# A change to a kernel

A Trainium2 kernel in raw Bass. Each change is traced through the code before it is run; then its result is given, and at the end why.

## The inputs

From the reference program:

~~~python
D_MODEL = 1024
BATCH = 1
SEQ = 256
DEPTH = 1
NSA_HEADS = 8
NSA_KV_GROUPS = 2
NSA_GROUP = NSA_HEADS // NSA_KV_GROUPS
NSA_HEAD_DIM = 64
ROPE_DIM = NSA_HEAD_DIM // 4
ROPE_THETA = 500000.0
CMP_BLOCK = 32
CMP_STRIDE = 16
CMP_HIDDEN = 256
SLC_BLOCK = 64
SLC_TOPK = 16
WINDOW = 512
Q_BLOCK = 128
RET_HEADS = 4
RET_QK_DIM = 128
RET_V_DIM = 256
RET_CHUNK = 128
RET_ROPE_THETA = 10000.0
D_FF = 2816
CONV_WIDTH = 3
EPS = 1e-6
NEG = -1e30
NSA_Q_W = NSA_HEADS * NSA_HEAD_DIM
NSA_KV_W = NSA_KV_GROUPS * NSA_HEAD_DIM
RET_QK_W = RET_HEADS * RET_QK_DIM
RET_V_W = RET_HEADS * RET_V_DIM
IN_SPLITS = (NSA_Q_W, 6 * NSA_KV_W, 3 * NSA_HEADS, RET_QK_W, RET_QK_W, RET_V_W, RET_V_W, 2 * D_MODEL)
IN_PROJ_W = sum(IN_SPLITS)
DEPTH_2 = 2
N_HEADS_A = 8
D_COMP_A = 32
D_V_A = 2 * D_COMP_A
WIDTH_A = N_HEADS_A * D_V_A
ROPE_DIMS = D_COMP_A // 4
WIDTH_B = 512
CONV_WIDTH_2 = 31
N_GROUPS_C = 4
GROUP_C = 128
WIDTH_C = N_GROUPS_C * GROUP_C
N_BRANCH = 3
def setup_inputs(seed=0):
    out = dict(first_inputs(seed))
    for name, value in second_inputs(seed + 1).items():
        if name != "x":
            out[name + "_2"] = value
    return out
def setup_inputs(seed=0):
    import zlib
    import numpy as np
    out = dict(_drawn_inputs(seed))
    spreads = {}
    factors = {'cmp_pe_k': 8.0,
     'cmp_pe_v': 8.0,
     'ret_gn_w': 6.322,
     'norm_ffn_w': 2.777,
     'ffn_conv_b': 4.691,
     'qnorm_g_2': 5.899,
     'knorm_g_2': 6.627,
     'lambda_q1_2': 8.0,
     'lambda_q2_2': 5.48,
     'subln_g_2': 6.386,
     'conv_b_2': 3.434,
     'conv_ln_g_2': 5.611,
     'conv_ln_b_2': 6.351,
     'b_gate_2': 8.0,
     'norm2_g_2': 3.185}
    for name, (base, spread) in spreads.items():
        noise = np.random.default_rng([zlib.crc32(name.encode()), seed]).standard_normal(out[name].shape)
        drawn = base * np.exp(spread * noise) if base else spread * noise
        out[name] = jnp.asarray(drawn.astype(out[name].dtype))
    for name, factor in factors.items():
        out[name] = (out[name] * factor).astype(out[name].dtype)
    return out
~~~

## The kernel

This version passes the check below. Parts that the changes do not touch are left out, as marked.

~~~python
import math
from contextlib import ExitStack
import numpy as np
import concourse.bass as bass
from concourse import mybir
F32 = mybir.dt.float32
R32 = mybir.dt.float32r
BF16 = mybir.dt.bfloat16
ALU = mybir.AluOpType
ACT = mybir.ActivationFunctionType
AXX = mybir.AxisListType.X
D = 1024
S = 256
EPS = 1e-6
NEG = -1e30
FF = 2816
NFT = FF // 128
CW = 2048
NRAW, NHI, AHEAD = 6, 4, 3
def cols(*spans):
    return [c for a, n in spans for c in range(a, a + n)]
def chunk_plan():
    plan, units = [], {}
    def wide(unit, name, layer, cs, nk, per):
        units[unit] = list(range(len(plan), len(plan) + -(-nk // per)))
        for k in range(0, nk, per):
            plan.append((name, layer, cs, k, per))
    def in1(unit, a, n):
        wide(unit, "w_in", 0, cols((a, n)), 8, 4)
    wide("q", "w_in", 0, cols(*[(64 * h, 64) for h in (0, 4, 1, 5, 2, 6, 3, 7)]), 8, 4)
    in1("kv1", 512, 512)
    in1("kv2", 1024, 280)
    in1("qr", 1304, 512)
    wide("cmpk", "cmp_w1_k", 0, cols((0, 256)), 16, 8)
    wide("cmpv", "cmp_w1_v", 0, cols((0, 256)), 16, 8)
    for n, unit in enumerate(("kr", "vr0", "vr1", "sg0", "sg1")):
        in1(unit, 1816 + 512 * n, 512)
    for n in range(4):
        in1(f"gm{n}", 4376 + 512 * n, 512)
    for f in range(2):
        wide(f"ya{f}", "w_nsa_branch", 0, cols((512 * f, 512)), 4, 4)
    for f in range(2):
        wide(f"yb{f}", "w_ret_branch", 0, cols((512 * f, 512)), 8, 4)
    for f in range(2):
        wide(f"mo{f}", "w_mix_out", 0, cols((512 * f, 512)), 8, 4)
    for f in range(NFT):
        wide(f"up0_{f}", "w_ffn_up", 0, cols((128 * f, 128), (FF + 128 * f, 128)), 8, 8)
    wide("dn0", "w_ffn_down", 0, cols((0, 1024)), NFT, 2)
    for l in range(2):
        qk = [64 * (4 * g + j) + 32 * c + d for g in range(2) for c in range(2) for j in range(4) for d in range(32)]
        wide(f"k{l}", "w_in_2", l, [512 + c for c in qk], 8, 4)
        wide(f"q{l}", "w_in_2", l, qk, 8, 4)
        for f in range(4):
            wide(f"glu{l}_{f}", "w_in_2", l, cols((1536 + 128 * f, 128), (2048 + 128 * f, 128)), 8, 8)
        wide(f"xf{l}", "w_in_2", l, cols((2560, 512)), 8, 4)
        wide(f"v{l}", "w_in_2", l, cols((1024, 512)), 8, 4)
        for n in GATES:
            wide(f"g{l}_{n}", "w_gate_2", l, cols((512 * n, 512)), 8, 4)
        for n in "cab":
            for f in range(2):
                wide(f"p{n}{l}_{f}", f"w_proj_{n}_2", l, cols((512 * f, 512)), 4, 4)
        for f in range(2):
            wide(f"out{l}_{f}", "w_out_2", l, cols((512 * f, 512)), 8, 4)
        for f in range(NFT):
            wide(f"up{l + 1}_{f}", "w_ffn_in_2", l, cols((128 * f, 128), (FF + 128 * f, 128)), 8, 8)
        for c in range(NFT // 2):
            halves = cols((512, 512), (0, 512)) if c in SEVEN else cols((0, 1024))
            units.setdefault(f"dn{l + 1}", []).append(len(plan))
            plan.append(("w_ffn_out_2", l, halves, 2 * c, 2))
            if c in SEVEN:
                plan.append((None, l, range(1024), 2 * c, 2))
    return plan, units
SEVEN = (1, 3, 5, 7)
GATES = (4, 5, 0, 1, 2, 3)
SEEDED = {f"g{l}_{n}" for l in range(2) for n in GATES}
SMALL = [
    ("ident", 128), ("mhalf", 16), ("gain0", 8), ("ropen", 64), ("ones", 128), ("madd", 32), ("m01", 32), ("bm", 8),
    ("w2k", 256), ("w2v", 128), ("pe", 32), ("fconv", 4 * 2 * NFT),
    ("gcol", 24), ("lam", 256), ("qkg", 128), ("subg", 128), ("cw", 248), ("cvec", 24), ("rope4", 32),
]
NEARLY = 216
SOFF, _n = {}, 0
for _name, _w in SMALL:
    SOFF[_name] = (_n, _w)
    _n += _w
NSMALL = _n
SEMAPHORES = (
    "pe_weights", "pe_turned", "pe_small", "act_hi", "act_out", "act_small", "dve_lo", "pool_lo", "dve_out", "dve_small",
    "pool_small", "d_raw0", "d_raw1", "d_raw2", "d_raw3", "d_raw4", "d_raw5", "d_x0", "d_x1", "d_small", "d_small2", "d_gain",
# ... lines 90 to 96 stand in the diff
        return self
    activation = tensor_tensor = tensor_scalar = scalar_tensor_tensor = tensor_reduce = tensor_copy = call
    reciprocal = bn_stats = bn_aggr = memset = affine_select = matmul = transpose = dma_start = call
    then_inc = wait_ge = call
class Engine:
    def __init__(self, op):
        self.op, self.passed = op, {}
    def wait_ge(self, sem, value):
        if self.passed.get(sem, 0) < value:
            self.passed[sem] = value
            self.op.wait_ge(SEM.get(sem), value)
SEM = {}
class Count:
    def __init__(self, known):
        self.known, self.value, self.now = known, {}, dict.fromkeys(SEMAPHORES, 0)
    def at(self, sem, *names, by=1):
        self.now[sem] += by
        self.name(sem, *names)
        return SEM.get(sem), by
    def name(self, sem, *names):
        for n in names:
            assert n not in self.value, n
            self.value[n] = sem, self.now[sem]
    def on(self, *name):
        return ("d_out", 0) if self.known is None else self.known[name]
    def mine(self, sem):
        return sem, self.now[sem]
class Banks:
    def __init__(self, known):
        self.known, self.ring, self.of, self.holds = known, [0, 1, 2, 3], {}, [None] * 8
    def take(self, name):
        b = self.ring.pop(0)
        self.ring.append(b)
        return b, self.fix(name, b)
    def fix(self, name, b):
        before, self.holds[b], self.of[name] = self.holds[b], name, b
        return before
    def keep(self, name, b):
        self.ring.remove(b)
        self.of[name], self.holds[b] = self.holds[b], name
    def give_back(self, b):
        self.ring.append(b)
    def find(self, name):
        return 0 if self.known is None else self.known[name]
def run(g):
    for _ in g:
        pass
def chain(*gs):
    for g in gs:
        yield from g
def steps(g, n):
    for _ in range(n):
        next(g, None)
def weave(front, back, n=1):
    for m in front:
        steps(back, n if m is None else m)
def behind(tt, place):
    if place < 3:
        return (2, (3, 1, 1)[place])[tt]
    return (2, int(place < 13))[tt]
def bc(ap, shape, ax):
    return ap.unsqueeze(ax).to_broadcast(shape)
def half(n):
    return slice(n * 512, n * 512 + 512)
def tok(tt):
    return slice(tt * 128, tt * 128 + 128)
def late_groups(tt, h):
    return [(4, 2, 7), (6, 2, 4)] if tt and h else [(4 * h, 4, 4 + 2 * tt + h)]
def sum_units(u):
    return ("mo0", "mo1") if u == "mo" else (f"{u}_0", f"{u}_1")
def rows_steps(u):
    chunks = UNITS[u]
    if u in SEEDED:
        for tt in range(2):
            for c, i in enumerate(chunks):
                for k in range(4):
# ... lines 173 to 207 left out
def place(nc, ctx):
    t = Tiles()
    base = 16640
    def at(name, kb, shape, dt=F32):
        n = int(np.prod(shape[1:])) * (2 if dt == BF16 else 4)
        assert base + int(kb * 1024) + n <= 229344, name
        return nc.alloc_sbuf_tensor_at(name, shape, dt, offset=base + int(kb * 1024))
    t.raw = [at(f"raw{i}", 8 * i, [128, CW]) for i in range(NRAW)]
# ... lines 216 to 220 left out
    t.gain = at("gain", 104, [128, D])
# ... lines 222 to 291 left out
    t.qst = at("qst", p + 24, [128, 8, 2, S], R32)
    t.v2 = [at(f"v2{i}", z + 8 + 2 * i, [128, 512]) for i in range(2)]
    t.gp = at("gp", z + 12, [128, 4, 288])
    y = z + 16.5
    t.qn = [at(f"qn{i}", y + (0, 2, 6, 8)[i], [128, 512]) for i in range(4)]
    t.sq = at("sq", y + 4, [128, 512])
    t.qh, t.ql = (at(n, y + a, [128, 4, S], R32) for n, a in (("qh", 6), ("ql", 20)))
    t.xf = [at(f"xf{i}", p + 40 + 2 * i, [128, 512]) for i in range(2)]
    t.T12 = [at(f"T12{i}", y + 10 + 2 * i, [128, S]) for i in range(2)]
    t.csT = at("csT", y + 14, [128, 2, S])
    t.cdT = at("cdT", y + 18, [128, 3, 128])
    t.E2 = [at(f"E2{i}", y + 2 * i, [128, S]) for i in range(2)]
    t.W2 = [at(f"W2{i}", y + 4 + i, [128, S]) for i in range(2)]
    t.WT = [at(f"WT{i}", y + 6 + 2 * i, [128, 2, S]) for i in range(2)]
    t.o2 = at("o2", y + 10, [128, 2, 512])
    t.csq = at("csq", y + 14, [128, 4, S])
    t.cv = at("cv", y + 20, [128, 4, S])
    t.mh.append(at("mh2", z, [128, 8, S], R32))
    t.ml.append(at("ml2", z + 8, [128, 8, S], R32))
    t.mg.append(at("mg2", z + 16, [128, 2, 2, 512]))
    t.osq = at("osq", y, [128, D])
    t.psum = ctx.enter_context(nc.psum_tensor("ps", [128, 8, 512], F32))
    t.ps = [t.psum[:, i, :] for i in range(8)]
    t.pb, t.sc, t.tp, t.ob = t.ps[0:4], t.ps[4:6], t.ps[6], t.ps[7]
    return t
def small(t, name):
    a, n = SOFF[name]
    return t.sm[:, a:a + n]
def weights(i, tile):
    kk = PLAN[i][4]
    return tile[:, 0:width(i)].rearrange("p (k n) -> p k n", k=kk)
NORMS = {"n0": ("in", None), "n1": ("mo", None), "n3": ("dn0", 3), "n4": ("out0", None),
         "n5": ("dn1", 5), "n6": ("out1", None)}
LATE = ("n1", "n4", "n6")
def sp_program(sp, t, ev, d):
    at, on = ev.at, ev.on
    offs = [0]
    for i in range(len(PLAN)):
        offs.append(offs[-1] + (0 if i in SUMS else 128 * width(i)))
    def load(sem, dst, src, *names):
        sp.op.dma_start(dst, src).then_inc(*at(sem, *names, by=16))
    def load_raw(i):
        if i >= NRAW:
            sp.wait_ge(*on("used", i - NRAW))
        src = d["in_w"][offs[i]:offs[i + 1]].rearrange("(p n) -> p n", p=128)
        if i < 3:
            for k in range(4):
                load(f"d_{('first', 'second', 'third')[i]}{k}", t.raw[i][:, half(k)], src[:, half(k)], ("raw", i, k))
            return
        load(f"d_raw{i % NRAW}", t.raw[i % NRAW][:, 0:width(i)], src, ("raw", i))
    def row(i):
        return d["in_rows"][i:i + 1, :].to_broadcast([128, D])
    def stack_k(l):
        for tt in range(2):
            sp.wait_ge(*on("free", ("k", l, "T", tt)))
        sp.wait_ge(*on("k rest zero", l))
        for j in range(4):
            for r, src in enumerate((t.kh, t.kh, t.kl)):
                load("d_k", t.kst[32 * r:32 * r + 32, j, :, :].bitcast(F32), src[32 * j:32 * j + 32, :, :].bitcast(F32),
                     *([("k stack", l)] * (j + r == 5)))
    def stack_q(l):
        for tt in range(2):
            sp.wait_ge(*on("free", ("q", l, "T", tt)))
        for j in range(4):
            for r, src in enumerate((t.qh, t.ql, t.qh)):
                load(f"d_q{j}", t.qst[32 * r:32 * r + 32, j:8:4, :, :].rearrange("p g c s -> p g (c s)").bitcast(F32),
                     src[32 * j:32 * j + 32, :, :].rearrange("p (g c) s -> p g (c s)", g=2).bitcast(F32),
                     *([("q stack", l, j)] * (r == 2)))
    def bias(l, j):
        n = GATES[j]
        load(f"d_bias{j % 2}", t.gain[:, half(j % 2)],
             d["in_bias"][l:l + 1, 512 * n:512 * n + 512].to_broadcast([128, 512]), ("gate bias", l, n))
    load("d_x0", t.x[:, 0, :], d["in_x"][0:128, :], ("x", "in", 0, 0), ("x", "in", 0, 1))
    load("d_small", t.sm[:, 0:NEARLY], d["in_small"][:, 0:NEARLY], ("small",))
    for i in range(len(PLAN)):
        if i == 1:
            load("d_x1", t.x[:, 1, :], d["in_x"][128:256, :], ("x", "in", 1, 0), ("x", "in", 1, 1))
        if i == 12:
            load("d_gain", t.gain[:, :], row(NORMS["n3"][1]), ("gain", "n3"))
        if i == 6:
            load("d_small2", t.sm[:, NEARLY:NSMALL], d["in_small"][:, NEARLY:NSMALL], ("small2",))
        if i == UNITS["up1_0"][0]:
            sp.wait_ge(*on("xn", "n3", 1, 1))
            load("d_gain", t.gain[:, :], row(NORMS["n5"][1]), ("gain", "n5"))
        if i == 8:
            sp.wait_ge(*on("squares", "n0", 1))
            load("d_dec", t.dec[:, :, :], d["in_dec"], ("dec",))
            load("d_ctab", t.ctab[:, :, :], d["in_ctab"], ("ctab",))
        if i == 30:
            sp.wait_ge(*on("pv", 15))
            load("d_gnw", t.gnw[:, :], row(7), ("gnw",))
        if i == 45:
            sp.wait_ge(*on("up starts", 0, "pe"))
            load("d_gf", t.gain_f[:, :], row(2), ("gain", "f3"))
        for l in range(2):
            if i == UNITS[f"xf{l}"][0]:
                sp.wait_ge(*on("q ends", l, "pe"))
                load("d_cs", t.csT[:, :, :], d["in_cs"], ("cs", l))
                load("d_cd", t.cdT[:, :, :], d["in_cd"], ("cd", l))
            if i == UNITS[f"v{l}"][0]:
                sp.wait_ge(*on("xn", ("n3", "n5")[l], 1, 1))
                bias(l, 0)
                bias(l, 1)
            for j in range(2, 6):
                if i == UNITS[f"g{l}_{GATES[j]}"][0]:
                    sp.wait_ge(*on("seeded", f"g{l}_{GATES[j - 2]}", 1))
                    bias(l, j)
            if i == UNITS[f"g{l}_{GATES[0]}"][1]:
                stack_k(l)
            if i == UNITS[f"g{l}_{GATES[1]}"][1]:
                stack_q(l)
        if i not in SUMS:
            load_raw(i)
    for tt, h in ((0, 0), (0, 1), (1, 0)):
        sp.wait_ge(*on("x", "dn2", tt, h))
        load("d_out", d["out"][tok(tt), half(h)], t.x[:, tt, half(h)])
    for piece in range(2):
        sp.wait_ge(*on("x", "dn2", 1, 1, piece))
        col = slice(512 + 256 * piece, 768 + 256 * piece)
        load("d_out", d["out"][tok(1), col], t.x[:, 1, col])
    sp.wait_ge(*ev.mine("d_out"))
def pe_program(pe, t, ev, pb):
    at, on = ev.at, ev.on
    ident = small(t, "ident")
    w2 = [small(t, n).rearrange("p (h d) -> p h d", h=2) for n in ("w2k", "w2v")]
    def take_bank(name):
        b, before = pb.take(name)
        if before:
            pe.wait_ge(*on("free", before))
        return b
    def signalled(ins, names, sem="pe_weights"):
        if names:
            ins.then_inc(*at(sem, *names))
    def mul3(o, sh, sl, mh, ml, start, stop, names=()):
        pe.op.matmul(o, sh, mh, start=start, stop=False, skip_group_check=True)
        pe.op.matmul(o, sh, ml, start=False, stop=False, skip_group_check=True)
        signalled(pe.op.matmul(o, sl, mh, start=False, stop=stop, skip_group_check=True), names)
    def product(o, a, b, start=True, stop=True, names=()):
        signalled(pe.op.matmul(o, a, b, start=start, stop=stop, skip_group_check=True), names, "pe_small")
    def fixed_bank(name, b):
        before = pb.fix(name, b)
        if before:
            pe.wait_ge(*on("free", before))
        return b
    def turned(name, after, src, n, b=None):
        b = take_bank(name) if b is None else fixed_bank(name, b)
        for w in after:
            pe.wait_ge(*on(*w))
        for j in range(n):
            ins = pe.op.transpose(t.ps[b][:, j * 128:j * 128 + 128], src[:, j * 128:j * 128 + 128], ident)
        ins.then_inc(*at("pe_turned", name))
    def rows(u, hi, lo, data=()):
        for w in data:
            pe.wait_ge(*on(*w))
        b, last = {}, 4 * len(UNITS[u]) - 1
        for what, i, k, kg, tt in rows_steps(u):
            if what == "mul":
# ... lines 449 to 458 left out
                mul3(t.pb[b[tt]][:, 0:n], hi[:, kg, tok(tt)], lo[:, kg, tok(tt)], wh[:, k, :], wl[:, k, :],
# ... lines 460 to 462 left out
    def feats(u, hi, lo, nk, data=None):
# ... lines 464 to 467 left out
        for p in range(pairs):
            for k in range(nk):
# ... lines 470 to 474 left out
                for f in range(2):
                    o = t.pb[b][:, f * S:f * S + S]
# ... lines 477 to 485 left out
    def short_rows(u, hi, lo):
# ... lines 487 to 489 left out
        for tt in range(2):
            b = take_bank((u, tt))
            for k in range(4):
                mul3(t.pb[b][:, :], hi[:, k, tok(tt)], lo[:, k, tok(tt)], wh[:, k, :], wl[:, k, :], k == 0, k == 3,
# ... lines 494 to 523 left out
    def heads_turned(name, src, nblk, after, banks=None):
# ... lines 525 to 549 left out
    def first_rows(tt, kind, *ks):
        for kg in ks:
# ... lines 552 to 563 left out
            signalled(pe.op.matmul(t.pb[first[tt]][:, :], a, w, start=kind == "uppers" and kg == 0, stop=bool(ends),
# ... lines 565 to 848 left out
    def ffn(n, norm, after):
        ev.name("pe_turned", ("up starts", n, "pe"))
# ... lines 851 to 926 left out
    def layer(l, norm):
# ... lines 928 to 944 left out
        ev.name("pe_weights", ("q ends", l, "pe"))
        pb.keep(("conv", l), 3)
# ... lines 947 to 1029 left out
        ev.name("pe_turned", ("attention ends", l, "pe"))
        pb.give_back(3)
        for f in range(2):
            run(rows(f"pa{l}_{f}", t.ath, t.atl, [("free", (("at", l), tt, 0)) for tt in range(2)]))
        run(rows(f"pb{l}_0", t.cvh, t.cvl, [("cv split", l)]))
        g = rows(f"pb{l}_1", t.cvh, t.cvl)
# ... lines 1036 to 1043 left out
def act_program(act, t, ev, pb):
    at, on = ev.at, ev.on
    st = t.st
    def bank(name):
        return t.ps[pb.find(name)]
    upto = [0]
    def first_splits(i, *ks):
        for k in ks:
            act.wait_ge(*on("raw", i, k))
            act.op.activation(t.whi[i][:, half(k)], t.raw[i][:, half(k)], ACT.Copy).then_inc(
                *at("act_hi", ("hi", i, k), *([("hi", i)] if k == 3 else [])))
        upto[0] = i + 1
    def splits(last):
        while upto[0] <= min(last, len(PLAN) - 1):
            i = upto[0]
            upto[0] += 1
            act.wait_ge(*on("raw", i))
# ... lines 1061 to 1063 left out
            act.op.activation(t.whi[i % NHI][:, c], t.raw[i % NRAW][:, c], ACT.Copy).then_inc(
# ... lines 1065 to 1083 left out
        act.op.activation(dst, src, ACT.Copy, scale=scale).then_inc(*at("act_out", ("free", name)))
    def copied_rows(u, dst, after=(), scale=None):
# ... lines 1086 to 1103 left out
    def norm_squares(norm, tt, after=(), halves=(0, 1)):
# ... lines 1105 to 1112 left out
    def pair_squares(tt):
        act.wait_ge(*ev.mine("act_small"))
# ... lines 1115 to 1259 left out
    def value_out(u, dst, after, scale=None):
# ... lines 1261 to 1265 left out
        after = [("kr", "rot", tt) for tt in range(2)] if n == 0 else [("pv", 15)]
# ... lines 1267 to 1276 left out
    def retention():
        for n in range(14):
            if n == 2:
                act.wait_ge(*on("free", ("sg1", 0)))
                act.wait_ge(*on("free", ("sg0", 0)))
                act.wait_ge(*ev.mine("act_out"))
# ... lines 1283 to 1286 left out
    act.wait_ge(*ev.mine("act_out"))
# ... lines 1288 to 1389 left out
    def layer(l, norm):
# ... lines 1391 to 1431 left out
        def sigmoids(k):
            for n in waiting[:k]:
                act.wait_ge(*ev.mine("act_out"))
# ... lines 1435 to 1438 left out
        def seed(k):
# ... lines 1440 to 1443 left out
            act.op.activation(bank(name)[:, :], t.gain[:, half((k - 3) // 2 % 2)], ACT.Copy).then_inc(
# ... lines 1445 to 1456 left out
                    seed(k)
                if tt and done and not now:
                    sigmoids(6)
            return out
        def fourier():
            for g in range(5):
                if g < 4:
                    act.wait_ge(*on("fourier 1", l, g))
                    if g >= 2:
                        act.wait_ge(*on("fourier 2", l, g - 2))
                    act.op.activation(t.T12[g % 2][:, :], t.sc[g % 2][:, 0:S], ACT.Copy).then_inc(
                        *at("act_out", ("T12", l, g)))
                if 1 <= g < 4:
                    seed(2 + g)
                if g >= 1:
                    upper(("fr hi", l, g - 1), t.frh[:, g - 1, :], (t.ob, t.tp)[(g - 1) % 2][:, 0:256], ("fourier 2", l, g - 1))
                yield 0
        lw = st[:, 128:160].rearrange("p (h t c) -> p h t c", h=8, t=2)
        nm = st[:, 160:192].rearrange("p (h t c) -> p h t c", h=8, t=2)
        def attention():
            yield
            for u in range(20):
                if 0 <= u - 2 < 16 and u % 2:
                    hd = (u - 2) // 2
                    act.wait_ge(*on("W2T", l, u - 2))
                    if hd >= 2:
                        act.wait_ge(*on("pv2", l, hd - 2))
                    else:
                        act.wait_ge(*on("q stack", l, 3))
                    act.op.activation(t.WT[hd % 2][:, :, :], t.tp[:, :].rearrange("p (k s) -> p k s", k=2),
                                      ACT.Copy).then_inc(*at("act_out", ("WT", l, hd)))
                if u < 16:
                    hd, tt = u // 2, u % 2
                    act.wait_ge(*on("max2", l, u))
                    if u >= 2:
                        act.wait_ge(*on("W2", l, u - 2))
                    for c in range(2):
                        s = t.sc[u % 2][:, c * S:c * S + S]
                        act.op.activation(s if c else t.E2[u % 2][:, :], s, ACT.Exp, bias=nm[:, hd, tt, c:c + 1],
                                          accum_out=lw[:, hd, tt, c:c + 1]).then_inc(
                            *at("act_out", *([("E2", l, u)] * c)))
                yield
        def after_attention():
            done.append(1)
            act.wait_ge(*on("o2", l, 7))
            act.op.activation(t.osq[:, :], t.o2[:, :, :].rearrange("p t n -> p (t n)"), ACT.Square).then_inc(
                *at("act_small", ("o2 sq", l)))
            act.wait_ge(*on("cv centred", l))
            act.op.activation(t.csq[:, :, :], t.cv[:, :, :], ACT.Square).then_inc(*at("act_small", ("cv sq", l)))
            sigmoids(2)
            yield 5
            sigmoids(2)
            yield 4
            heads_upper(("at", l), 4, t.ath)
            sigmoids(6)
            yield 3
            run(back)
            act.wait_ge(*on("cv scaled", l))
            for f in range(4):
                act.op.activation(t.csq[:, f, :], t.cv[:, f, :], ACT.Silu, scale=cvec[:, l, 1, f:f + 1],
                                  bias=cvec[:, l, 2, f:f + 1]).then_inc(*at("act_small", *([("cv silu", l)] * (f == 3))))
            upper(("cv hi", l), t.cvh[:, :, :], t.csq[:, :, :], ("cv silu", l))
        back = chain(*[rows(f"g{l}_{n}", gate_out(n)) for n in GATES],
                     *[rows(f"pc{l}_{f}") for f in range(2)])
        weave(chain(fourier(), attention(), after_attention()), back, 2)
        run(back)
        for f in range(2):
            run(rows(f"pa{l}_{f}"))
        run(rows(f"pb{l}_0"))
        g = rows(f"pb{l}_1")
        steps(g, 2)
        mixed_upper(f"out{l}", 0)
        run(g)
        mixed_upper(f"out{l}", 1)
        to_x(f"out{l}", f"n{4 + 2 * l}", [])
# ... lines 1532 to 1538 stand in the diff
        pool.wait_ge(*on("small"))
        pool.wait_ge(*on(*after))
        pool.op.tensor_tensor(o, a, small(t, "mhalf")[:, 0:a.shape[-1]], ALU.pow).then_inc(*at("pool_small", name))
    def norm_power(norm, tt):
        power(("rs", norm, tt), st[:, 6 + tt:7 + tt], st[:, 4 + tt:5 + tt], ("mean", norm, tt))
    def start(norm, tt):
        if norm == "n3":
            power(("rs", norm, tt), st[:, 24 + 2 * tt:26 + 2 * tt], st[:, 20 + 2 * tt:22 + 2 * tt], ("mean", norm, tt))
# ... lines 1547 to 1552 stand in the diff
                          pattern=[[-1, 128]], channel_multiplier=1).then_inc(*at("pool_small", ("mkb",)))
    pool.op.memset(t.kcs[:, :, :, :].bitcast(F32), 0.0).then_inc(*at("pool_small"))
    pool.op.memset(t.cpT[:, :], 0.0).then_inc(*at("pool_small"))
    pool.op.memset(t.VC[:, :, :], 0.0).then_inc(*at("pool_small", ("rest zero",)))
    def split(i):
        pool.wait_ge(*on("raw", i))
        pool.wait_ge(*on("hi", i))
        for k in range(4):
            pool.op.tensor_tensor(t.wlo[i % NRAW][:, half(k)], t.raw[i % NRAW][:, half(k)],
                                  t.whi[i % NHI][:, half(k)].bitcast(F32), ALU.subtract).then_inc(
                *at("pool_lo", *([("lo", i)] if k == 3 else [])))
    for tt in range(2):
        norm_power("n0", tt)
    for tt in range(2):
        pool.wait_ge(*on("k roped", tt))
        for gr in range(2):
            k = t.qkv[tt][:, 768:1280].rearrange("p (j g d) -> p j g d", j=2, g=4)[:, :, gr, :]
            pool.op.tensor_copy(t.kd[tt][:, gr, :, :, :], bc(k, [128, 2, 2, 64], 2)).then_inc(
                *at("pool_small", *([("k twice", tt)] * gr)))
    for tt in range(2):
        pool.wait_ge(*on("free", ("kr", tt)))
        pool.op.tensor_tensor(t.ra[2 + tt][:, :], t.ra[2 + tt][:, :], t.rb[tt][:, :], ALU.add).then_inc(
            *at("pool_small", ("kr", "rot", tt)))
    for k in range(4):
        power(("ret rs", k), st[:, 200 + 2 * k:202 + 2 * k], st[:, 192 + 2 * k:194 + 2 * k], ("ret var", k))
        if k in (1, 2):
            pool.wait_ge(*on("sg silu"))
            pool.wait_ge(*on("gnw"))
            pool.op.tensor_tensor(t.sg[:, k - 1, :], t.sg[:, k - 1, :], t.gnw[:, :], ALU.mult).then_inc(
                *at("pool_small", ("sg gained", k - 1)))
    for tt in range(2):
        norm_power("n1", tt)
    for f in range(NFT + 6):
        if f in POOL_UP:
            split(*UNITS[f"up0_{f}"])
        if f >= 6:
            pool.wait_ge(*on("g hi", 0, f - 6))
            pool.op.tensor_tensor(t.glo[:, f - 6, :], t.fg[(f - 6) % 4][:, :], t.ghi[:, f - 6, :].bitcast(F32),
                                  ALU.subtract).then_inc(*at("pool_small", ("g", 0, f - 6)))
    start("n3", 0)
    rope4 = small(t, "rope4").rearrange("p (t a n) -> p t a n", t=2, a=2)
    def normed_and_roped(l, w, tt):
        n = 2 * (w == "k") + tt
        q = t.qn[n][:, :].rearrange("p (g d) -> p g d", d=32)
        ss, rs = st[:, 128 + 16 * n:144 + 16 * n], st[:, 192 + 16 * n:208 + 16 * n]
        power(("qk rs", l, w, tt), rs, ss, ("qk mean", l, w, tt))
        pool.wait_ge(*ev.mine("pool_small"))
        pool.op.tensor_tensor(q, q, bc(rs, [128, 16, 32], 2), ALU.mult).then_inc(*at("pool_small"))
        pool.wait_ge(*ev.mine("pool_small"))
        pool.wait_ge(*on("lambda", l))
        a, b = (st[:, o:o + 128].rearrange("p (g d) -> p g d", d=8) for o in (256, 384))
        cosb, sinb = (rope4[:, tt, j, :].unsqueeze(1) for j in range(2))
        v = q[:, :, 0:8]
        pool.op.tensor_tensor(a, v, cosb.to_broadcast([128, 16, 8]), ALU.mult).then_inc(*at("pool_small"))
        pool.op.tensor_tensor(b[:, :, 0:4], v[:, :, 4:8], sinb[:, :, 0:4].to_broadcast([128, 16, 4]),
                              ALU.mult).then_inc(*at("pool_small"))
        pool.op.tensor_tensor(b[:, :, 4:8], v[:, :, 0:4], sinb[:, :, 4:8].to_broadcast([128, 16, 4]),
                              ALU.mult).then_inc(*at("pool_small"))
        pool.wait_ge(*ev.mine("pool_small"))
        pool.op.tensor_tensor(v, a, b, ALU.add).then_inc(*at("pool_small", (w, l, "roped", tt)))
    def layer(l, norm, norm_before_ffn):
        split(UNITS[f"k{l}"][1])
        start(norm, 1)
        pool.wait_ge(*on("xn", norm, 1, 1))
        split(UNITS[f"q{l}"][1])
        pool.wait_ge(*on("got", f"dn{l}", 1, 1))
        pool.op.memset(t.gp[:, :, :], 0.0).then_inc(*at("pool_small", ("gp zero", l)))
        for w, stack in (("k", t.kst), ("q", t.qst)):
            for tt in range(2):
                normed_and_roped(l, w, tt)
            pool.wait_ge(*ev.mine("pool_small"))
            pool.op.memset(stack[96:128, :, :, :].bitcast(F32), 0.0).then_inc(
                *at("pool_small", (f"{w} rest zero", l)))
            pool.wait_ge(*ev.mine("pool_small"))
        for i in [i for n in GATES for i in UNITS[f"g{l}_{n}"]][1:]:
            split(i)
# ... lines 1629 to 1632 left out
        for f in range(2):
            for tt in range(2):
                m = t.mg[1][:, f, tt, :]
                pool.wait_ge(*on("free", (f"pa{l}_{f}", tt)))
                pool.op.tensor_tensor(m, m, t.gm2[:, f, tt, :], ALU.add).then_inc(
                    *at("pool_small", ("two merged", l, f, tt)))
# ... lines 1639 to 1642 left out
    def g_sums(n, c):
# ... lines 1644 to 1646 left out
        def less(dst, a, b, names=()):
            pool.op.tensor_tensor(dst, a, b, ALU.subtract).then_inc(*at("pool_small", *names))
        pool.wait_ge(*on("fg", n, 2 * c + 1))
        pool.wait_ge(*ev.mine("pool_small"))
        less(s5, a21, a22)
        less(s7, a11, a21)
        pool.wait_ge(*ev.mine("pool_small"))
        less(s6, a11, s5)
        pool.wait_ge(*ev.mine("pool_small"))
        less(s3, a12, s6, [("g sums", n, c, "whole")])
        pool.wait_ge(*on("g sums hi", n, c))
        pool.op.tensor_tensor(t.gsl[SEVEN.index(c)][:, :, :], t.gs[:, :, :],
                              t.gsh[SEVEN.index(c)][:, :, :].bitcast(F32), ALU.subtract).then_inc(
            *at("pool_small", ("g sums", n, c)))
# ... lines 1661 to 1663 left out
def dve_program(dve, t, ev, pb):
    at, on = ev.at, ev.on
    st = t.st
    upto = [0]
    def bank(name):
        return t.ps[pb.find(name)]
    def pair(name):
        return bank(name)[:, :].rearrange("p (f s) -> p f s", f=2)
    def await_own(sem="dve_small"):
        dve.wait_ge(*ev.mine(sem))
    def first_splits(i, *ks):
        for k in ks:
            dve.wait_ge(*on("raw", i, k))
            dve.wait_ge(*on("hi", i, k))
            dve.op.tensor_tensor(t.wlo[i][:, half(k)], t.raw[i][:, half(k)], t.whi[i][:, half(k)].bitcast(F32),
                                 ALU.subtract).then_inc(*at("dve_lo", ("lo", i, k), *([("lo", i)] if k == 3 else [])))
        upto[0] = i + 1
    def weight_sums(i):
        src, dst = t.raw[i % NRAW], t.raw[(i + 1) % NRAW]
# ... lines 1683 to 1689 left out
        dve.op.tensor_tensor(dst[:, 1536:2048], dst[:, 1024:1536], src[:, 1536:2048], ALU.add).then_inc(
            *at("dve_small", ("raw", i + 1)))
    def splits(last):
        while upto[0] <= min(last, len(PLAN) - 1):
# ... lines 1694 to 1697 left out
            dve.wait_ge(*on("raw", i))
# ... lines 1699 to 1703 left out
            dve.op.tensor_tensor(t.wlo[i % NRAW][:, c], t.raw[i % NRAW][:, c], t.whi[i % NHI][:, c].bitcast(F32),
# ... lines 1705 to 1725 left out
    def lower(names, dst, src, hi, after, sem="dve_out"):
# ... lines 1727 to 1749 left out
    def norm_scaled(norm, tt):
        dst, rs = t.xn[tt], st[:, 6 + tt:7 + tt]
        dve.wait_ge(*on("rs", norm, tt))
        dve.wait_ge(*on("gain", norm))
# ... lines 1754 to 1756 left out
        for h in range(2):
            dve.op.scalar_tensor_tensor(dst[:, half(h)], src[:, half(h)], rs, t.gain[:, half(h)], ALU.mult,
                                        ALU.mult).then_inc(*at("dve_small", ("xn", norm, tt, h)))
    def gained(tt, h):
        await_own("dve_out")
        dve.wait_ge(*on("gain", "f3"))
# ... lines 1763 to 2225 left out
    def layer(l, norm):
# ... lines 2227 to 2252 left out
        def conv_some(n):
            for f, j in todo[:n]:
                acc = t.pb[3][:, (f % 2) * S:(f % 2) * S + S]
                if (f, j) == (0, 0):
                    dve.wait_ge(*on("free", pb.find(("conv", l))))
# ... lines 2258 to 2262 left out
                if j == 0:
                    ins = dve.op.tensor_scalar(acc, t.gp[:, f, 0:S], cw[:, f, 0:1], cvec[:, 0, f:f + 1],
                                               ALU.mult, ALU.add)
                else:
                    ins = dve.op.scalar_tensor_tensor(t.cv[:, f, :] if j == 30 else acc, t.gp[:, f, j:j + S],
                                                      cw[:, f, j:j + 1], acc, ALU.mult, ALU.add)
                ins.then_inc(*at("dve_small"))
                tap[f % 2] = ev.mine("dve_small")
            del todo[:n]
        def qk_out(w, tt):
# ... lines 2273 to 2275 left out
            gain = small(t, "qkg").rearrange("p (l w d) -> p l w d", l=2, w=2)[:, l, int(w == "k"), :]
            dve.wait_ge(*on("qk squares", l, w, tt))
            dve.op.tensor_tensor(g16(t.qn[n][:, :]), g16(bank((f"{w}{l}", tt))[:, :]), bc(gain, [128, 16, 32], 1),
# ... lines 2279 to 2325 left out
        def combine(u):
# ... lines 2327 to 2332 left out
            factor = ev.mine("dve_small")
# ... lines 2334 to 2361 left out
        def blocks_added(src, name):
            dve.op.tensor_tensor(t.csq[:, 0:2, :], src[:, 0:2, :], src[:, 2:4, :], ALU.add).then_inc(*at("dve_small"))
            await_own()
            dve.op.tensor_tensor(t.csq[:, 0, :], t.csq[:, 0, :], t.csq[:, 1, :], ALU.add).then_inc(
                *at("dve_small", name))
        def after_attention():
            conv_some(len(todo))
            ev.name("dve_small", ("free", ("conv", l)))
            await_own()
            blocks_added(t.cv, ("cv added", l))
            o16 = t.o2[:, :, :].rearrange("p t (h d) -> p (t h) d", d=64)
            ss, rs = st[:, 240:256], st[:, 256:272]
            subg = small(t, "subg").rearrange("p (l d) -> p l d", l=2)[:, l, :]
            z = (1 - li) ** 2
            dve.wait_ge(*on("cv sum", l))
            dve.op.scalar_tensor_tensor(t.cv[:, :, :], bc(t.sc[0][:, 0:S], [128, 4, S], 1), -1.0 / 512, t.cv[:, :, :],
                                        ALU.mult, ALU.add).then_inc(*at("dve_small", ("cv centred", l)))
            dve.wait_ge(*on("o2 sq", l))
            dve.op.tensor_reduce(ss, t.osq[:, :].rearrange("p (g d) -> p g d", d=64), AXX, ALU.add).then_inc(
                *at("dve_small"))
            await_own()
            dve.op.tensor_scalar(ss, ss, 1.0 / 64 / z, EPS / z, ALU.mult, ALU.add).then_inc(
                *at("dve_small", ("o2 mean", l)))
            dve.wait_ge(*on("cv sq", l))
            blocks_added(t.csq, ("cv sq added", l))
            dve.op.tensor_tensor(o16, o16, bc(subg, [128, 16, 64], 1), ALU.mult).then_inc(*at("dve_small"))
            await_own()
            dve.wait_ge(*on("o2 rs", l))
            dve.op.tensor_tensor(o16, o16, bc(rs, [128, 16, 64], 2), ALU.mult).then_inc(
                *at("dve_small", ("o2 normed", l)))
            yield 2
            dve.wait_ge(*on("cv var", l))
            dve.op.tensor_scalar(st[:, 272:274], t.sc[1][:, 0:2], 1.0 / 512, EPS, ALU.mult, ALU.add).then_inc(
                *at("dve_small", ("cv mean", l)))
            dve.wait_ge(*on("cv rstd", l))
            for tt in range(2):
                dve.op.tensor_copy(t.W2[tt][:, 0:128], st[:, 274 + tt:275 + tt].to_broadcast([128, 128])).then_inc(
                    *at("dve_small", ("cv rs", l, tt)))
            yield 7
            heads_lower(("at", l), 4, t.atl, t.ath)
            dve.wait_ge(*on("cv rsT", l))
            dve.op.tensor_tensor(t.cv[:, :, :], t.cv[:, :, :], bc(t.sc[0][:, 0:S], [128, 4, S], 1), ALU.mult).then_inc(
                *at("dve_small", ("cv scaled", l)))
            yield 3
            run(back)
            lower([("cv split", l)], t.cvl[:, :, :], t.csq[:, :, :], t.cvh[:, :, :], ("cv hi", l))
        def branch_out(b, f):
            def out(tt):
                name = (f"p{'abc'[b]}{l}_{f}", tt)
                g, m = t.gm2[:, 2 * b + f, tt, :], t.mg[1][:, f, tt, :]
                dve.wait_ge(*on("got", *name))
                dve.wait_ge(*on("gate", l, 2 * b + f))
                dve.op.tensor_tensor(m if b == 2 else g, bank(name)[:, :], g, ALU.mult).then_inc(
                    *at("dve_out", ("free", name)))
                if b == 1:
                    await_own("dve_out")
                    dve.wait_ge(*on("two merged", l, f, tt))
                    dve.op.tensor_tensor(m, m, g, ALU.add).then_inc(*at("dve_small", ("merged", f"out{l}", f, tt)))
            return out
        back = chain(*[rows(f"g{l}_{n}") for n in GATES],
                     *[rows(f"pc{l}_{f}", branch_out(2, f)) for f in range(2)])
        weave(chain(fourier(), attention(), after_attention()), back, 2)
        run(back)
        for f in range(2):
            run(rows(f"pa{l}_{f}", branch_out(0, f)))
        run(rows(f"pb{l}_0", branch_out(1, 0)))
        g = rows(f"pb{l}_1", branch_out(1, 1))
        steps(g, 1)
        mixed_lower(f"out{l}", 0)
        run(g)
        mixed_lower(f"out{l}", 1)
        to_x(f"out{l}", f"n{4 + 2 * l}")
        ffn(l + 1, f"n{4 + 2 * l}", None if l else "n5")
    layer(0, "n3")
    layer(1, "n5")
def programs(engines, t, ev, pb, d):
# ... lines 2438 to 2444 stand in the diff
    with ctx:
        t = place(nc, ctx)
        SEM.clear()
        told, turns = Count(None), Banks(None)
        programs({n: Engine(Rehearsal()) for n in ("pe", "act", "dve", "pool", "sp")}, t, told, turns, d)
        for name in SEMAPHORES:
            SEM[name] = ctx.enter_context(nc.semaphore(name))
        ev = Count(told.value)
        ops = {"pe": nc.tensor, "act": nc.scalar, "dve": nc.vector, "pool": nc.gpsimd, "sp": nc.sync}
        programs({n: Engine(op) for n, op in ops.items()}, t, ev, Banks(turns.of), d)
        assert ev.value == told.value
def _pack(arrays):
    parts = []
    for name, layer, cs, k0, kk in PLAN:
        if name is None:
            continue
        w = arrays[name][layer]
        b = w[k0 * 128:(k0 + kk) * 128, :][:, np.asarray(cs)]
        parts.append(np.ascontiguousarray(b.reshape(kk, 128, len(cs)).transpose(1, 0, 2)).reshape(-1))
    return np.concatenate(parts)
def _small(a):
    f = np.float32
    sm = np.zeros((128, NSMALL), f)
    def put(name, v):
        o, n = SOFF[name]
        v = np.asarray(v)
        v = v.reshape(v.shape[0], -1)
        assert v.shape[1] == n, (name, v.shape)
        sm[:v.shape[0], o:o + n] = v
    def every(v):
        return np.broadcast_to(np.asarray(v).reshape(1, -1), (128, np.asarray(v).size))
    put("ident", np.eye(128, dtype=f))
    put("ones", np.ones((128, 128), f))
    put("mhalf", np.full((128, 16), -0.5, f))
    put("gain0", a["norm_mix_w"][0].reshape(8, 128).T)
    def rope(dim, theta):
        half = dim // 2
        inv = np.power(f(theta), -np.arange(half, dtype=f) / f(half)).astype(f)
        ang = (np.arange(S, dtype=f)[:, None] * inv[None, :]).astype(f).astype(np.float64)
        c, s = np.cos(ang).astype(f), np.sin(ang).astype(f)
        t = np.stack([np.concatenate([c, c], 1), np.concatenate([-s, s], 1)], 1)
        return t.reshape(2, 128, 2, dim).transpose(1, 0, 2, 3)
    put("ropen", rope(16, 500000.0))
    put("rope4", rope(8, 500000.0))
    ctab = np.ascontiguousarray(rope(128, 10000.0).reshape(128, 2, 256))
    seen = (np.arange(16)[None, :] * 16 + 31 <= np.arange(S)[:, None])
    put("madd", np.where(seen, 0.0, NEG).astype(f).reshape(2, 128, 16).transpose(1, 0, 2))
    put("m01", seen.astype(f).reshape(2, 128, 16).transpose(1, 0, 2))
    put("bm", (np.arange(120)[:, None] // 15 == np.arange(8)[None, :]).astype(f))
    put("w2k", np.tile(a["cmp_w2_k"][0].reshape(2, 128, 1, 64), (1, 1, 2, 1)).transpose(1, 0, 2, 3))
    put("w2v", a["cmp_w2_v"][0].reshape(2, 128, 64).transpose(1, 0, 2))
    put("pe", np.stack([a[n][0].reshape(16, 128).T for n in ("cmp_pe_k", "cmp_pe_v")], 1))
    fc = np.concatenate([a["ffn_conv_w"][0], a["ffn_conv_b"]], 0)
    put("fconv", fc.reshape(4, 2, NFT, 128).transpose(3, 2, 1, 0))
    put("gcol", np.stack([a["norm_ffn_w"][0], a["norm2_g_2"][0], a["norm2_g_2"][1]]).reshape(3, 8, 128)
        .transpose(2, 0, 1))
    put("lam", every(np.stack([a[n] for n in ("lambda_q1_2", "lambda_k1_2", "lambda_q2_2", "lambda_k2_2")], 1)))
    put("qkg", every(np.stack([a["qnorm_g_2"], a["knorm_g_2"]], 1)))
    put("subg", every(a["subln_g_2"]))
    put("cw", a["conv_w_2"].reshape(2, 31, 4, 128).transpose(3, 0, 2, 1))
    put("cvec", np.stack([a[n].reshape(2, 4, 128) for n in ("conv_b_2", "conv_ln_g_2", "conv_ln_b_2")], 1)
        .transpose(3, 0, 1, 2))
    lg = np.log1p(-np.exp2(-5.0 - np.arange(4, dtype=np.float64)))
    j, i = np.arange(128)[:, None], np.arange(256)[None, :]
    full = np.concatenate([i - j, (i - j)[:, 0:128]], 1)[:, None, :]
    dec = np.where(full >= 0, np.exp(lg[None, :, None] * np.maximum(full, 0)), 0.0) * 128 ** -0.5
    n = np.arange(256)
    cs = 2 * np.pi * ((n[:, None] * n[None, :]) % 256) / 256
    cs = np.concatenate([np.cos(cs)[:, 0:129], np.sin(cs)[:, 1:128]], 1).astype(f).reshape(2, 128, 256).transpose(1, 0, 2)
    m = np.arange(128)
    cd = 2 * np.pi * ((m[:, None] * m[None, :]) % 128) / 128
    cd = (np.stack([np.cos(cd), -np.sin(cd), np.sin(cd)], 1) / math.sqrt(256 * 128)).astype(f)
    return sm, {"dec": dec.astype(f), "ctab": ctab, "cs": np.ascontiguousarray(cs), "cd": cd}
def kernel(**inputs):
    import concourse.bacc as _bacc
    from concourse import mybir as _mybir
# ... lines 2521 to 2526 left out
    arrays = {"in_w": _pack(a), "in_small": sm, "in_rows": rows, "in_bias": a["b_gate_2"],
# ... lines 2528 to 2536 left out
~~~

## The check

Each version is built for the chip and then run in the instruction-level simulator with its race detector on. The run must end, and the outputs must be finite and agree with the reference within bounds. A version can fail by a data race, a semaphore race, a deadlock, NaN or inf, wrong values, a read of memory that it has not written, or a refusal by the build. The simulator fills memory that was never written with NaN and refuses most reads of bytes that still belong to an earlier tile.

## Change 1, to the kernel above

~~~diff
--- before.py
+++ after.py
@@ -90,7 +90,7 @@
     "d_bias0", "d_bias1", "d_dec", "d_ctab", "d_gnw", "d_gf", "d_cs", "d_cd", "d_out",
     "d_k", "d_q0", "d_q1", "d_q2", "d_q3",
     "d_first0", "d_first1", "d_first2", "d_first3", "d_second0", "d_second1", "d_second2", "d_second3",
-    "d_third0", "d_third1", "d_third2", "d_third3",
+    "d_third0", "d_third1", "d_third2", "d_third3", "d_acc",
 )
 class Rehearsal:
     def call(self, *args, **named):
@@ -1532,7 +1532,7 @@
         ffn(l + 1, f"n{4 + 2 * l}", None if l else "n5")
     layer(0, "n3")
     layer(1, "n5")
-def pool_program(pool, t, ev, pb):
+def pool_program(pool, t, ev, pb, d_in):
     at, on = ev.at, ev.on
     st = t.st
     def power(name, o, a, after):
@@ -1547,6 +1547,8 @@
         else:
             norm_power(norm, tt)
     pool.op.memset(t.zero[:, :], 0.0).then_inc(*at("pool_small", ("zero",)))
+    pool.wait_ge(*on("raw", 3))
+    pool.op.dma_start(t.raw[4][:, 0:512], d_in, accum_op=ALU.add).then_inc(*at("d_acc", ("acc",), by=16))
     pool.op.memset(t.mkb[:, :], 0.0).then_inc(*at("pool_small"))
     pool.wait_ge(*ev.mine("pool_small"))
     pool.op.affine_select(out=t.mkb[:, :], in_=t.mkb[:, :], compare_op=ALU.is_ge, fill=NEG, base=0,
@@ -2438,7 +2440,7 @@
     pe_program(engines["pe"], t, ev, pb)
     act_program(engines["act"], t, ev, pb)
     dve_program(engines["dve"], t, ev, pb)
-    pool_program(engines["pool"], t, ev, pb)
+    pool_program(engines["pool"], t, ev, pb, d["in_w"][0:65536].rearrange("(p n) -> p n", p=128))
     sp_program(engines["sp"], t, ev, d)
 def program(nc, d):
     ctx = ExitStack()
~~~

### Trace

1. The diff, hunk by hunk.
 - Hunk 1 appends the semaphore `"d_acc"` to `SEMAPHORES`.
 - Hunk 2 gives `pool_program` a fifth parameter `d_in`.
 - Hunk 3, after the memset of `t.zero`, adds `pool.wait_ge(*on("raw", 3))` and an accumulating DMA from `d_in` into `t.raw[4][:, 0:512]`. It counts 16 on `d_acc` under the name `("acc",)`.
 - Hunk 4 passes `d["in_w"][0:65536]` viewed as `[128, 512]`.

2. Shapes and plumbing. 65536 / 128 = 512, so source and destination are both [128, 512]. `t.raw[4]` is `at("raw4", 32, [128, CW])`, F32 by default, at byte 16640 + 32768 = 49408 of each partition. The access covers the first 2048 of its 8192 bytes, so it is in bounds. `Rehearsal` maps `dma_start` and `then_inc` to `call`, and `at` accepts `by=16`. Both passes record `("acc",)` at 16 on `d_acc`, so `ev.value == told.value` can hold. The call site and signature agree.

3. Legality. The Trainium skill's DMA page ties accumulate during DMA to the GpSimd queue, and this DMA is issued through `pool.op`, which is `nc.gpsimd`. The destination is SBUF, not PSUM. `d_acc` is a new semaphore with one producer and one increment of 16. No printed line waits on it, so no wait can be met by a wrong increment.

4. What chunk 4 is. In `chunk_plan`, "q" takes chunks 0 and 1, "kv1" takes 2 and 3, and "kv2" is `in1("kv2", 1024, 280)`, giving chunks 4 and 5. Each "kv2" chunk has four k-blocks of 280 columns, 1120 words. SP therefore loads chunk 4 into `t.raw[4][:, 0:1120]`, which wholly contains columns 0:512.

5. Does the wait on `("raw", 3)` order the new DMA against that load? In `load_raw`, i = 0, 1, 2 use the quarter semaphores, and i = 3 uses `d_raw3` and names `("raw", 3)` at 16. For i = 4 the semaphore is `d_raw4`, and the `used` wait is skipped because 4 < `NRAW` = 6. No SP wait stands between i = 3 and i = 4. So SP may issue load 4 while load 3 is in flight, and Pool wakes when `d_raw3` reaches 16. At that moment nothing says that load 4 has landed.

6. Could queue order stand in for the missing wait? The accumulate goes out on Pool's queue and the load on SP's. The skill's DMA page says that even DMAs through the same engine are not ordered in their writes, and that only the full completion count shows landed data. It warns specifically that an accumulating DMA reads its destination and writes it later, so a plain write landing between is lost. The order would need a wait on `("raw", 4)`, and the added lines wait on 3. SP in turn never waits on `("acc",)`. The pair SP-write and Pool read-modify-write on bytes 49408 to 51455 is unordered in both directions.

7. Readers of the same bytes. ACT's `splits` does `act.wait_ge(*on("raw", i))` for i = 4 and then copies from `t.raw[i % NRAW][:, c]`; DVE's `splits` likewise waits on `("raw", i)` and subtracts from that buffer. Some lines of these functions are left out, but the printed waits name `raw`, not `acc`. So the accumulate's write is also unordered with these reads. Slot 4's next load, i = 10, waits on `("used", 4)`, whose definition is left out; no printed line joins it to `d_acc`.

8. Neighbours on Pool. The following memset of `t.mkb` and the `pool.wait_ge(*ev.mine("pool_small"))` count only `pool_small`, unaffected by the DMA. The new wait is on a load that SP issues without depending on Pool: loads 0 to 5 need no `used` wait, and no other printed SP wait precedes i = 4. No cycle forms.

9. Contents. Should the accumulate read before load 4 lands, it adds to bytes nothing has written, NaN in the simulator. Should it come after, columns 0:512 of the "kv2" weights become chunk 4 plus words of chunk 0, and wrong keys and values may follow. Both depend on timing.

10. Weighing. The missing order between SP's load of `raw[4]` and Pool's accumulate holds on every schedule and arises at the very start, before any output exists. An unwritten read or wrong values need a particular arrival. The forecast is a data race over `t.raw[4][:, 0:512]`.

Verdict before the run: it fails with a data race (chance of passing: 2 in 100).

### Result

The version failed with a data race.

~~~text
RaceCondition: Single-core race (core 0)
READ(raw4_53) without proper synchronization with prior op WRITE(raw4_53) that updates d_raw4 to 16, but this READ only waited on d_raw4 >= 0. Both are SDMA packets (numbered per (queue, engine) ring, over the whole run, in the order their producers registered them): prior is packets on HWDGE queue of SP (qSPDynamicHW) engines 0,1,2,3,4,5,6,7,8,9,10,11,12,13,14,15 (#16 on engine 0); current is packets on SWDGE queue 0 (qPoolDynamic) engines 0,1,2,3,4,5,6,7,8,9,10,11,12,13,14,15 (#0 on engine 0): different DMA queues, and nothing but a waited semaphore orders packets across queues. Remedy: wait [cut]
Prior Instruction I-12641 :  SP DMACopy out=[dt.float32@raw4_53_set:[[2048, 128], [1, 1120]]] in=[dt.float32@in_w_set+1048576:[[1120, 128], [1, 1120]]] queue=qSPDynamicHW mode=Copy oob_is_err=True cce_op=AluOpType.bypass single_packet=False ant_dge_precooked=True  update:S[d_raw4]+=16
Current Instruction I-12057 :  PL DMACopy wait:S[d_raw3]>=16 out=[dt.float32@raw4_53_set:[[2048, 128], [1, 512]]] in=[dt.float32@in_w_set:[[512, 128], [1, 512]]] queue=qPoolDynamic mode=Copy oob_is_err=True cce_op=AluOpType.add single_packet=False ant_dge_precooked=False  update:S[d_acc]+=16
~~~

## Trying a fix

Steps 5 and 6: Pool's I-12057 waits only on d_raw3 >= 16, so its READ of raw4 is unordered with SP's I-12641, which raises d_raw4. By step 9, waiting for chunk 4 would corrupt weights; zeroing, accumulating, then loading after "acc" keeps them. The remedy text is cut.

~~~diff
--- before.py
+++ after.py
@@ -334,4 +334,6 @@
         if i >= NRAW:
             sp.wait_ge(*on("used", i - NRAW))
+        if i == 4:
+            sp.wait_ge(*on("acc"))
         src = d["in_w"][offs[i]:offs[i + 1]].rearrange("(p n) -> p n", p=128)
         if i < 3:
@@ -1548,4 +1550,6 @@
             norm_power(norm, tt)
     pool.op.memset(t.zero[:, :], 0.0).then_inc(*at("pool_small", ("zero",)))
+    pool.op.memset(t.raw[4][:, 0:512], 0.0).then_inc(*at("pool_small"))
+    pool.wait_ge(*ev.mine("pool_small"))
     pool.wait_ge(*on("raw", 3))
     pool.op.dma_start(t.raw[4][:, 0:512], d_in, accum_op=ALU.add).then_inc(*at("d_acc", ("acc",), by=16))
~~~

The accumulate now reads zeros whose memset has completed, and load 4 waits for d_acc >= 16, then replaces columns 0:512 with the true weights. Readers that wait on d_raw4 come after both. Pool needs only load 3, which SP issues earlier, so no cycle forms. The extra pool_small count is followed by named counts. The remaining risk is a left-out tile that shares these bytes at the start; that is unlikely. Chance of passing: 92 in 100.

The patched version passed the check.

The run confirms the pair of edits together: the zeroing with its wait, and SP's wait on `("acc",)`. Neither was tested alone, and the patched version was not run on a chip. The patch cures the race. It gives up the overlap of load 4 and SP's later loads with the accumulate, and load 4 overwrites the sum. The kept wait on `("raw", 3)` protects nothing and could go. The forecast's "unlikely" about a left-out tile was a guess.

## Why change 1 failed

The Trainium skill's DMA page supplies the rule that decides the case: DMAs on different queues are not ordered by themselves, and a wait on the earlier DMA's completion semaphore before the later one is issued orders them. Before the change, load 4 was the first printed access to its slot, and the printed readers wait for `("raw", 4)`.

A chip is exposed too: the same page says a plain write landing between an accumulate's read and its write is lost, and if the sum lands after the load, chunk 4's weights are altered (not run).

The trace in hindsight. The forecast was right, and for the real cause. Step 5 decided it, with step 6 supplying the rule.

Step 7 rests partly on left-out lines of `splits` and on the left-out definition of `used`. Its second fault, readers of chunk 4 not waiting for `acc`, was not reported. The patched version lacks it: SP waits for `acc` before load 4, and those readers wait for that load. Step 9's unwritten read and altered weights remain not run; the patched version zeroes the bytes first and loads the true weights last.

To carry over. When an added DMA reads or accumulates into a buffer that another DMA loads on another queue, check its order against that buffer's own load: either it waits for that load, here `("raw", 4)` and not `("raw", 3)`, or the load waits for it. Check too that later writers of those bytes, and later readers where the new DMA writes them, come after its semaphore, and that the bytes hold the values that the readers need.
